# A change to a kernel

A Trainium2 kernel in Tile. Each change is traced through the code before it is run; then its result is given, and at the end why.

## The inputs

From the reference program:

~~~python
D_MODEL = 1024
BATCH = 1
SEQ = 2048
DEPTH = 1
DEC_BATCH = 8
DEC_SEQ = 1
PAST_LEN = 2048
PAGE_SIZE = 128
HEAD_DIM = 64
ATTN_HEADS = 8
ATTN_KV_HEADS = 2
WINDOW = 128
N_BUCKETS = 32
MAX_DISTANCE = 128
GLA_HEADS = 4
GLA_DK = 64
GLA_DV = 128
GLA_RANK = 16
GLA_TAU = 16.0
GLA_CHUNK = 64
ATTN_WIDTH = ATTN_HEADS * HEAD_DIM
GLA_WIDTH = GLA_HEADS * GLA_DV
MIX_WIDTH = ATTN_WIDTH + GLA_WIDTH
D_FF = -(-8 * D_MODEL // (3 * 256)) * 256
SPLIT_SIZES = (ATTN_WIDTH, ATTN_KV_HEADS * HEAD_DIM, ATTN_KV_HEADS * HEAD_DIM,
               GLA_HEADS * GLA_DK, GLA_HEADS * GLA_DK, GLA_WIDTH, GLA_WIDTH, GLA_RANK)
IN_WIDTH = sum(SPLIT_SIZES)
EPS = 1e-6
kernel_name = "hymba_swa_sink_gla_decode_step"
_drawn_inputs = setup_inputs
def setup_inputs(seed: int = 0) -> dict:
    key = jax.random.key(seed)
    ks = jax.random.split(key, 20)
    wb = min(WINDOW, PAST_LEN)
    def nrm(k, shape, scale):
        return scale * jax.random.normal(k, shape, jnp.float32)
    return {
        "x_prompt": nrm(ks[0], (BATCH, SEQ, D_MODEL), 1.0),
        "x_sample": nrm(ks[1], (DEC_BATCH, DEC_SEQ, D_MODEL), 1.0),
        "cache_k": nrm(ks[2], (DEPTH, DEC_BATCH, wb, ATTN_KV_HEADS, HEAD_DIM), 1.0),
        "cache_v": nrm(ks[3], (DEPTH, DEC_BATCH, wb, ATTN_KV_HEADS, HEAD_DIM), 1.0),
        "state_gla": nrm(ks[4], (DEPTH, DEC_BATCH, GLA_HEADS, GLA_DK, GLA_DV), 0.3),
        "attn_norm_g": 1.0 + nrm(ks[5], (DEPTH, D_MODEL), 0.1),
        "w_in": nrm(ks[6], (DEPTH, D_MODEL, IN_WIDTH), D_MODEL ** -0.5),
        "q_norm_g": 1.0 + nrm(ks[7], (DEPTH, HEAD_DIM), 0.1),
        "k_norm_g": 1.0 + nrm(ks[8], (DEPTH, HEAD_DIM), 0.1),
        "attn_sinks": nrm(ks[9], (DEPTH, ATTN_HEADS), 0.5),
        "rel_bias": nrm(ks[10], (N_BUCKETS, ATTN_HEADS), 0.5),
        "w_gla_gate2": nrm(ks[11], (DEPTH, GLA_RANK, GLA_HEADS * GLA_DK), GLA_RANK ** -0.5),
        "b_gla_gate": nrm(ks[12], (DEPTH, GLA_HEADS * GLA_DK), 0.1),
        "gla_norm_g": 1.0 + nrm(ks[13], (DEPTH, GLA_DV), 0.1),
        "w_o": nrm(ks[14], (DEPTH, MIX_WIDTH, D_MODEL), MIX_WIDTH ** -0.5),
        "ffn_norm_g": 1.0 + nrm(ks[15], (DEPTH, D_MODEL), 0.1),
        "w_gate": nrm(ks[16], (DEPTH, D_MODEL, D_FF), D_MODEL ** -0.5),
        "w_up": nrm(ks[17], (DEPTH, D_MODEL, D_FF), D_MODEL ** -0.5),
        "w_down": nrm(ks[18], (DEPTH, D_FF, D_MODEL), D_FF ** -0.5),
    }
def setup_inputs(seed=0):
    import zlib
    import numpy as np
    out = dict(_drawn_inputs(seed))
    spreads = {}
    factors = {'q_norm_g': 5.025, 'attn_sinks': 23.607}
    for name, (base, spread) in spreads.items():
        noise = np.random.default_rng([zlib.crc32(name.encode()), seed]).standard_normal(out[name].shape)
        drawn = base * np.exp(spread * noise) if base else spread * noise
        out[name] = jnp.asarray(drawn.astype(out[name].dtype))
    for name, factor in factors.items():
        out[name] = (out[name] * factor).astype(out[name].dtype)
    return out
~~~

## The kernel

This version passes the check below. Parts that the changes do not touch are left out, as marked.

~~~python
import math
from contextlib import ExitStack
import numpy as np
import concourse.bass as bass
import concourse.tile as tile
from concourse import mybir
from concourse.masks import make_identity
from concourse._compat import with_exitstack
F32 = mybir.dt.float32
F32R = mybir.dt.float32r
BF16 = mybir.dt.bfloat16
U8 = mybir.dt.uint8
# ... lines 13 to 15 left out
PSUM = bass.MemoryType.PSUM
DRAM = bass.MemoryType.DRAM
P = 128
D = 1024
KD = 8
NT = 2048
NB = NT // P
ND = 8
HD = 64
DFF = 2816
NF = DFF // P
IN_W = 2320
EPS = 1e-6
NEG = -1.0e30
# ... lines 30 to 37 stand in the diff
def hymba_kernel(ctx: ExitStack, tc: tile.TileContext, I, O, X=None, phases=3):
    nc = tc.nc
    X = X or {}
    def pool(stack, name, bufs, **kw):
        return stack.enter_context(tc.tile_pool(name=name, bufs=bufs, reuse_waits="tile", **kw))
    const = ctx.enter_context(tc.tile_pool(name="const", bufs=1))
    dram = ctx.enter_context(tc.tile_pool(name="dram", bufs=1, space=DRAM))
    small = ctx.enter_context(tc.tile_pool(name="small", bufs=6))
    ext_d = dram.tile([8, 384], F32, name="ext_d")
    nT_d = [dram.tile([P, 2, KD, 256], F32, name=f"nT_d{i}") for i in range(NB // 2)]
    mix_d = [dram.tile([P, 2, KD, P], F32, name=f"mix_d{i}") for i in range(NB)]
    lr_d = [dram.tile([16, 256], F32, name=f"lr_d{i}") for i in range(NB // 2)]
    vdec_d = dram.tile([ND, 512], F32, name="vdec_d")
    rdec_d = dram.tile([ND, 512], F32, name="rdec_d")
    r_d = [dram.tile([P, 512], F32, name=f"r_d{i}") for i in range(NB)]
    nc.scalar.preload_act_table_set("natural_log_exp_and_others")
    ident = const.tile([P, P], F32, name="ident")
    make_identity(nc, ident)
# ... lines 56 to 59 left out
    nTdec = const.tile([P, KD, 40], F32R, name="nTdec")
    mixdec = const.tile([P, KD, 40], F32R, name="mixdec")
    nc.gpsimd.memset(nTdec.bitcast(F32), 0.0)
    nc.gpsimd.memset(mixdec.bitcast(F32), 0.0)
    lrTdec = const.tile([16, ND], F32, name="lrTdec")
    w2 = const.tile([16, 256], F32, name="w2")
    gg = const.tile([P, 1], F32, name="gg")
    bT = const.tile([P, 2], F32, name="bT")
    nbT = const.tile([P, 2], F32, name="nbT")
    def split(h, l, src, eng=None):
        nc.scalar.copy(h, src)
        (eng or nc.vector).tensor_tensor(l, src, h.bitcast(F32), ALU.subtract)
    def fold(ps, w, pool):
        t = pool.tile([P, 512], F32, tag="rt", name="fold", bufs=1)[:ND]
        nc.scalar.copy(t[:, :w], ps[32:40, :w])
        nc.vector.tensor_tensor(t[:, :w], ps[0:ND, :w], t[:, :w], ALU.add)
        return t
    def mm3(ps, lh, ll, rh, rl, start, stop):
        nc.tensor.matmul(ps, lh, rh, start=start, stop=False)
        nc.tensor.matmul(ps, lh, rl, start=False, stop=False)
        nc.tensor.matmul(ps, ll, rh, start=False, stop=stop)
    def rstd(ss, n, scale, cols=1):
        v = small.tile([P, 32], F32, tag="rs_v", name="rs_v")
        r = small.tile([P, 32], F32, tag="rs_r", name="rs_r")
        nc.vector.tensor_scalar(v[:n, :cols], ss, scale, EPS, ALU.mult, ALU.add)
        nc.gpsimd.tensor_tensor(r[:n, :cols], v[:n, :cols], nhalf[:n, :cols], ALU.pow)
        return r[:n, :cols]
    def rstd_fast(ss, n, scale, cols):
        v = small.tile([P, 16], F32, tag="rf_v", name="rf_v")
        y = small.tile([P, 16], F32, tag="rf_y", name="rf_y")
        t = small.tile([P, 16], F32, tag="rf_t", name="rf_t")
        v, y, t = v[:n, :cols], y[:n, :cols], t[:n, :cols]
        nc.vector.tensor_scalar(v, ss, scale, EPS, ALU.mult, ALU.add)
        nc.scalar.activation(y, v, AF.Ln, scale=2.0 ** -44)
        nc.scalar.activation(y, y, AF.Exp, scale=-0.5, bias=lnb[:n])
        nc.vector.scalar_tensor_tensor(t, v, -0.5, y, ALU.mult, ALU.mult)
        nc.vector.tensor_tensor(t, t, y, ALU.mult)
        nc.vector.scalar_tensor_tensor(y, t, 1.5, y, ALU.add, ALU.mult)
        return y
    def norm_T(xt, n, gB, dst, junk, ps_pool, ps_tag, out=None):
        ss = small.tile([P, 1], F32, tag="ss", name="ss")
        nc.scalar.activation(junk, xt[:n].rearrange("p (k t) -> p k t", k=KD), AF.Square, accum_out=ss[:n])
        r = rstd(ss[:n], n, 1.0 / D)
        out = xt if out is None else out
        nc.vector.scalar_tensor_tensor(out[:n], xt[:n], r[:, 0:1], gB[:n], ALU.mult, ALU.mult)
        for hf in range(2):
            ps = ps_pool.tile([P, 512], F32, tag=ps_tag, name="ps_nT")
            for c in range(4):
                k = 4 * hf + c
                nc.tensor.transpose(ps[:, c * n:(c + 1) * n], out[:n, k * P:(k + 1) * P], ident[:n, :n])
            pv = ps[:, :4 * n].rearrange("p (c t) -> p c t", c=4)
            split(*dst(slice(4 * hf, 4 * hf + 4)), pv)
    with ExitStack() as ph:
        pc = pool(ph, "a_const", 1)
        sp = pool(ph, "a_s", 3)
        wl = pool(ph, "a_wl", 2)
# ... lines 116 to 118 left out
        wk = pool(ph, "a_wk", 2)
# ... lines 120 to 122 left out
        acc = pool(ph, "a_acc", 2, space=PSUM)
        trp = pool(ph, "a_tr", 2, space=PSUM)
        scp = pool(ph, "a_sc", 1, space=PSUM)
        ppp = pool(ph, "a_pp", 2, space=PSUM)
        aux = pool(ph, "a_aux", 1, space=PSUM)
# ... lines 128 to 138 left out
        def load_wq(k, nk):
            wr = stage().rearrange("p (k n) -> p k n", k=2)[:, :nk]
            nc.sync.dma_start(wr, w_in[:, k:k + nk, 0:512])
            split(WA[:, 0, k:k + nk, 0:512], WA[:, 1, k:k + nk, 0:512], wr)
        def load_wkv(k):
            wr = stage().rearrange("p (k n) -> p k n", k=4)
            nc.sync.dma_start(wr, w_in[:, k:k + 4, 512:768])
            split(WA[:, 0, k:k + 4, 512:768], WA[:, 1, k:k + 4, 512:768], wr)
        def load_lr():
            wr = sp.tile([P, KD, 16], F32, tag="S", name="wlr")
            nc.sync.dma_start(wr, w_in[:, :, 2304:2320])
            split(WA[:, 0, :, 768:784], WA[:, 1, :, 768:784], wr)
        def load_wr(k):
            wr = stage()
# ... lines 153 to 172 left out
            ps = acc.tile([P, 512], F32, tag="acc", name="ps_d")
# ... lines 174 to 178 left out
            ps = acc.tile([P, 512], F32, tag="acc", name="ps_dd")
# ... lines 180 to 222 left out
            nT = nTp.tile([P, 2, KD, P], F32R, tag="nT", name="nT")
# ... lines 224 to 233 left out
            ks = rp.tile([P, 272], F32, tag="ks", name="ks", bufs=2)
# ... lines 235 to 247 left out
            ps = trp.tile([P, 512], F32, tag="tr", name="ps_q")
# ... lines 249 to 256 left out
            ps = trp.tile([P, 512], F32, tag="tr", name="ps_k")
# ... lines 258 to 274 left out
        def attend(b):
# ... lines 276 to 283 left out
            S = []
# ... lines 285 to 316 left out
                po = aux.tile([P, 512], F32, tag="aux", name="po")
                for kt in kts:
                    ps = ppp.tile([P, 512], F32, tag="pp", name="ps_p")
# ... lines 320 to 331 left out
        def decode_a():
            with ExitStack() as decs:
# ... lines 334 to 348 left out
                pks = rp.tile([P, 272], F32, tag="ks", name="pks", bufs=2)
# ... lines 350 to 358 left out
                ps = aux.tile([P, 512], F32, tag="aux", name="ps_dq")
# ... lines 360 to 376 left out
                    ps = trp.tile([P, 512], F32, tag="tr", name="ps_dk")
# ... lines 378 to 391 left out
                ps = aux.tile([P, 512], F32, tag="aux", name="ps_sk")
# ... lines 393 to 396 left out
                ps = aux.tile([P, 512], F32, tag="aux", name="ps_dt")
# ... lines 398 to 408 left out
                ps = aux.tile([P, 512], F32, tag="aux", name="ps_dp")
# ... lines 410 to 413 left out
                ps = aux.tile([P, 512], F32, tag="aux", name="ps_do")
# ... lines 415 to 422 left out
                for v in range(2):
                    rows = slice(v * 64, (v + 1) * 64)
                    src = ps[rows, 0:64].rearrange("p (n h) -> p h n", h=8)[:, 4 * v:4 * v + 4, :]
                    split(mixdec[rows, 0:4, 0:ND], mixdec[rows, 0:4, 32:40], src)
        def make_bias():
            with tc.tile_pool(name="a_ext", bufs=1) as ep:
# ... lines 429 to 435 left out
                ps = aux.tile([P, 512], F32, tag="aux", name="ps_ext")
# ... lines 437 to 443 left out
                    ps = ppp.tile([P, 512], F32, tag="pp", name="ps_rev")
# ... lines 445 to 464 left out
        for b in range(NB):
            if b + 2 < NB:
                front(b + 2)
            if 1 < b + 1 < NB:
                project(b + 1)
                if b + 1 < NB - 2:
                    project_r(b + 1)
            attend(b)
            if b >= 1:
                next(dec, None)
            if b == 3:
                nc.sync.dma_start(gg, I["gla_norm_g"].rearrange("o d -> d o"))
                nc.sync.dma_start(w2, I["w_gla_gate2"][0])
                for p in range(2):
                    nc.sync.dma_start(bT[:, p:p + 1], I["b_gla_gate"][0:1, p * P:(p + 1) * P].rearrange("o d -> d o"))
                nc.gpsimd.tensor_scalar(nbT, bT, -1.0, None, ALU.mult)
                for nm_, cache in (("k_win_sample", "cache_k"), ("v_win_sample", "cache_v")):
                    nc.sync.dma_start(O[nm_][0, :, 0:P - 1].rearrange("n t h d -> n t (h d)"),
                                      I[cache][0, :, 1:P].rearrange("n t h d -> n t (h d)"))
        project_r(NB - 2)
# ... lines 485 to 494 stand in the diff
        v = wr.rearrange("p (k n) -> p k n", k=2)
        if k0 >= 4:
            return [(v, w_o[k0 * P:(k0 + 2) * P, cols].rearrange("(k p) n -> p k n", p=P))]
        return [(v[64 * h:64 * h + 64], w_o[h * 256 + k0 * 64:h * 256 + (k0 + 2) * 64, cols]
                 .rearrange("(k p) n -> p k n", p=64)) for h in range(2)]
    def add_h(h, n, dh, ps):
        hv = h[:n, dh * 512:(dh + 1) * 512]
        nc.vector.tensor_tensor(hv, ps[:n], hv, ALU.add)
        if n == ND:
# ... lines 504 to 510 stand in the diff
        wl = pool(ph, "b_wl", 2)
        dp = pool(ph, "b_dec", 1)
        lp = pool(ph, "b_lm", 1)
        gtp = pool(ph, "b_gt", 2)
# ... lines 515 to 520 stand in the diff
        acc = pool(ph, "b_acc", 2, space=PSUM)
        lvp = pool(ph, "b_lv", 2, space=PSUM)
        pop = pool(ph, "b_po", 1, space=PSUM)
        pstp = pool(ph, "b_pst", 1, space=PSUM)
        WV = wbv.tile([P, 2, KD, 512], F32R, name="WV")
        WQ1 = wq1.tile([P, 2 * KD * 256 + 128], F32R, name="WQ1")[:, 0:2 * KD * 256].rearrange("p (s k n) -> p s k n", s=2, k=KD // 2)
        W3 = wq0.tile([P, 2, KD // 2, 512], F32R, name="W3")
        def wq(i, k, nk=1):
            W = (W3, WQ1)[k // 4]
            return W[:, i, k % 4] if nk == 1 else W[:, i, k % 4:k % 4 + nk]
        def wv(i, k, nk=1):
            return WV[:, i, k] if nk == 1 else WV[:, i, k:k + nk]
        w_in = I["w_in"][0].rearrange("(k p) n -> p k n", p=P)
        def load_wv(k):
            wr = wraw.tile([P, 2, 512], F32, tag="wr", name="wrb")
            loads.append(nc.sync.dma_start(wr, w_in[:, k:k + 2, 1280:1792]))
            split(WV[:, 0, k:k + 2], WV[:, 1, k:k + 2], wr)
        loads = []
        with tc.tile_pool(name="b_stage", bufs=2, side="right", reuse_waits="tile") as stg:
            for k in range(KD):
                wr = stg.tile([P, 512], F32, tag="wr", name="wrq")
                loads.append(nc.sync.dma_start(wr, w_in[:, k, 768:1280]))
                split(wq(0, k), wq(1, k), wr)
        wraw = pool(ph, "b_wraw", 3, side="right")
# ... lines 545 to 572 left out
        def front_b(pp):
            W = 264 if pp == 0 else 256
            nT = zT[:, :, :, 0:264] if pp % 2 == 0 else zT[:, :, :, 264:520]
# ... lines 576 to 585 left out
            for o in range(4):
                ps = acc.tile([P, 512], F32, tag="acc", name="ps_qk")
                for k in range(KD):
                    cs = slice(o * P, (o + 1) * P)
# ... lines 590 to 597 left out
            def gates():
                la = gtp.tile([P, 528], F32, tag="la", name="la", bufs=1)
                t = gtp.tile([P, 528], F32, tag="Bt", name="Bt")
                def parts(x, p):
                    return [x[:, p * 256:(p + 1) * 256]] + ([x[:, 512 + p * ND:512 + (p + 1) * ND]] if pp == 0 else [])
                for p in range(2):
                    if p == 0 or pp == 0:
                        bank = acc.tile([P, 512], F32, tag="acc", name="ps_g")
# ... lines 606 to 622 left out
                    ps = acc.tile([P, 512], F32, tag="acc", name="ps_v")
# ... lines 624 to 650 left out
        def gla_b(pp):
# ... lines 652 to 693 left out
            ps = aux.tile([P, 512], F32, tag="aux", name="ps_d")
# ... lines 695 to 711 left out
            ps = aux.tile([P, 512], F32, tag="aux", name="ps_kd")
# ... lines 713 to 717 left out
            for c in range(2):
# ... lines 719 to 722 left out
                for p in range(2):
                    g = 2 * p + c
                    last = p == 1
# ... lines 726 to 747 left out
                ss = small.tile([P, 4], F32, tag="ss4", name="ss4")
# ... lines 749 to 756 left out
                ps = aux.tile([P, 512], F32, tag="aux", name="ps_m")
# ... lines 758 to 764 left out
        def decode_b():
# ... lines 766 to 778 left out
                    ps = aux.tile([P, 512], F32, tag="aux", name="ps_bo")
# ... lines 780 to 794 left out
            yield
            r = wl.tile([P, 512], F32, tag="r", name="rd", bufs=3)[:ND]
            nc.sync.dma_start(r, rdec_d)
            o2 = dp.tile([P, 32], F32, name="o2")
            nc.vector.tensor_tensor(o2, oT, oT, ALU.mult)
            ps = aux.tile([P, 512], F32, tag="aux", name="ps_b2")
            nc.tensor.matmul(ps[:, 0:32], ones, o2, start=True, stop=True)
            rr = rstd(ps[:, 0:32], P, 1.0 / P, 32)
            nc.vector.tensor_tensor(oT, oT, rr, ALU.mult)
            ps = aux.tile([P, 512], F32, tag="aux", name="ps_br")
            for hh in range(4):
                nc.tensor.transpose(ps[:, hh * ND:(hh + 1) * ND], r[:ND, hh * P:(hh + 1) * P], ident[:ND, :ND])
            mT = dp.tile([P, 4, ND], F32, name="mT")
# ... lines 808 to 852 stand in the diff
            gla_b(pp)
# ... lines 854 to 1031 stand in the diff
    n = np.maximum(dist, 0)
    nf = np.maximum(n, 1).astype(np.float32)
    large = 16 + (np.log(nf / 16) / np.float32(math.log(MAX_DISTANCE / 16)) * 16).astype(np.int32)
    bucket = np.where(n < 16, n, np.minimum(large, N_BUCKETS - 1))
    valid = (dist >= 0) & (dist < 128)
    t = np.zeros((33, 384), np.float32)
    t[bucket[valid], m[valid]] = 1.0
    t[32, ~valid] = NEG
    return t
def _lmask():
    s = np.arange(P)[:, None]
    cols = []
    for H in LEVELS:
        j = np.arange(64)[None, :] // H
        cols.append(((s // (2 * H)) == j) & ((s % (2 * H)) < H))
    return np.concatenate(cols, 1).astype(np.float32)
_INS = ["x_prompt", "x_sample", "cache_k", "cache_v", "state_gla", "attn_norm_g", "w_in", "q_norm_g", "k_norm_g",
        "attn_sinks", "rel_bias", "w_gla_gate2", "b_gla_gate", "gla_norm_g", "w_o", "ffn_norm_g", "w_gate", "w_up", "w_down"]
# ... lines 1050 to 1052 left out
def kernel(**inputs):
# ... lines 1054 to 1056 left out
    arrays, I, O = {}, {}, {}
    consts = {"c_onehot": _onehot(), "c_lmask": _lmask(), "c_flip": np.ascontiguousarray(np.eye(P, dtype=np.float32)[::-1])}
    for name in _INS + list(consts):
        a = np.ascontiguousarray(consts[name] if name in consts else inputs[name])
        arrays[f"in_{name}_dram"] = a
        I[name] = nc.dram_tensor(f"in_{name}_dram", a.shape, mybir.dt.from_np(a.dtype), kind="ExternalInput").ap()
    for name, shape in _OUTS:
        O[name] = nc.dram_tensor(f"out_{name}_dram", shape, F32, kind="ExternalOutput").ap()
# ... lines 1065 to 1068 left out
~~~

## The check

Each version is built for the chip and then run in the instruction-level simulator with its race detector on. The run must end, and the outputs must be finite and agree with the reference within bounds. A version can fail by a data race, a semaphore race, a deadlock, NaN or inf, wrong values, a read of memory that it has not written, or a refusal by the build. The simulator fills memory that was never written with NaN and refuses most reads of bytes that still belong to an earlier tile. Tile gives a tile its slot at its first write; tiles of one tag take their slots in the order in which the code first writes them, while other ready work may be reordered; a deadlock over slots is found when the kernel is built. The race detector takes semaphore waits and drains, with what follows from them, as order. Queue order serves between TensorE's matmuls and transposes, except in the row-tile case below; on another engine it does not order a compute instruction's write after an earlier compute instruction's read, whatever the distance. It also counts as data races, when nothing orders them, two engines on one PSUM bank and 32-partition quadrant, reads included; two matmuls from different row tiles of one tiling mode into one bank and quadrant; and two Pool instructions in which different Q7 cores both read or both write the same 16 partitions, the cores being counted from each operand's start partition. A wait on an engine's compute instruction covers its earlier compute instructions. Most reads of SBUF or PSUM bytes last written under another tensor's name are refused, padding included.

## Change 1, to the kernel above

~~~diff
--- before.py
+++ after.py
@@ -30,8 +30,11 @@
 N_BUCKETS = 32
 MAX_DISTANCE = 128
 LEVELS = (64, 32, 16, 8, 4, 2, 1)
-HALVES = ((0, 256), (256, 520))
-GROUPS = ((0, 8), (8, 16), (16, 22))
+NP = NF // 2
+GROUPS = ((0, 3), (3, 6), (6, 9), (9, 11))
+WIDTHS = (512, 516)
+PIECES = (((0, 512),), ((0, 258), (258, 516)))
+PRODS = ("P1", "P6", "P2", "P7", "P5", "P4", "P3")
 def bcast_rows(ap_1d, n, parts=P):
     return bass.AP(ap_1d.tensor, ap_1d.offset, [[0, parts], [1, n]])
 @with_exitstack
@@ -485,10 +488,11 @@
         project_r(NB - 1)
     if phases < 2:
         return dict(mix=mix_d, nT=nT_d, mixdec=mixdec)
-    late = pool(ctx, "late", 1, side="right")
-    zT = late.tile([P, 2, KD, 520], F32R, name="zT")
-    h_d = [dram.tile([P, D], F32, name=f"h_d{i}") for i in range(4)]
+    h_d = [dram.tile([P, D], F32, name=f"h_d{i}") for i in range(NB)]
     hdec_d = dram.tile([ND, D], F32, name="hdec_d")
+    zc_d = [[dram.tile([P, 2, KD // 2, WIDTHS[sb]], F32, name=f"zc_d{sb}_{q}") for q in PRODS] for sb in range(2)]
+    md_d = [[dram.tile([P, 4, 7, p1 - p0, P], F32, name=f"md_d{sb}_{g}") for g, (p0, p1) in enumerate(GROUPS)]
+            for sb in range(2)]
     w_o = I["w_o"][0]
     def load_wo(wr, k0, dh):
         cols = slice(dh * 512, dh * 512 + 512)
@@ -504,7 +508,6 @@
             nc.vector.tensor_tensor(hv, ps[32:40], hv, ALU.add)
         return hv
     with ExitStack() as ph:
-        wsp = pool(ph, "b_ws", 1)
         pad = pool(ph, "b_pad", 1)
         pc = pool(ph, "b_const", 1)
         bdp = pool(ph, "b_bd", 1)
@@ -515,6 +518,7 @@
         wbv = pool(ph, "b_wv", 1)
         qkp = pool(ph, "b_qk", 2)
         wk = pool(ph, "b_wk", 2)
+        zT = pool(ph, "b_nT", 1, side="right").tile([P, 2, KD, 520], F32R, name="zT")
         wq1 = pool(ph, "b_wq1", 1, side="right")
         wq0 = pool(ph, "b_wq0", 1, side="right")
         aux = pool(ph, "b_aux", 2, space=PSUM)
@@ -808,45 +812,6 @@
             nc.vector.tensor_tensor(mT, oT.rearrange("p (n h) -> p h n", h=4), ps[:, 0:32].rearrange("p (h n) -> p h n", h=4), ALU.mult)
             nc.vector.tensor_scalar(mT, mT, gg, None, ALU.mult)
             split(mixdec[:, 4:8, 0:ND], mixdec[:, 4:8, 32:40], mT)
-        def mixer_out_0():
-            ws = wsp.tile([P, 4 * D], F32, name="ws")
-            gBf = ws[:, 0:D]
-            nc.sync.dma_start(gBf, bcast_rows(I["ffn_norm_g"], D))
-            for i in range(4):
-                nc.sync.dma_start(zT[:, :, :, i * P:(i + 1) * P].bitcast(F32), mix_d[i])
-            for dh, W in enumerate((wq, wv)):
-                for k0 in range(0, KD, 2):
-                    wr = wraw.tile([P, 2, 512], F32, tag="wr", name="wro")
-                    for dst, src in load_wo(wr.rearrange("p k n -> p (k n)"), k0, dh):
-                        nc.sync.dma_start(dst, src)
-                    split(W(0, k0, 2), W(1, k0, 2), wr)
-            def product(ti):
-                c0, n = ti * P, P if ti < 4 else ND
-                h = ws[:, (1 + ti % 3) * D:(2 + ti % 3) * D]
-                nc.sync.dma_start(h[:n], I["x_prompt"][0, c0:c0 + P, :] if ti < 4 else I["x_sample"].rearrange("n o d -> (n o) d"))
-                for dh, W in enumerate((wq, wv)):
-                    ps = acc.tile([P, 512], F32, tag="acc", name="ps_wo")
-                    for k in range(KD):
-                        if ti < 4:
-                            mm3(ps, zT[:, 0, k, c0:c0 + n], zT[:, 1, k, c0:c0 + n], W(0, k), W(1, k), k == 0, k == KD - 1)
-                        else:
-                            for hl in range(2):
-                                nc.tensor.matmul(ps[:40], mixdec[:, k], W(hl, k), start=k == 0 and hl == 0,
-                                                 stop=k == KD - 1 and hl == 1)
-                    add_h(h, n, dh, ps)
-                nc.sync.dma_start(h_d[ti] if ti < 4 else hdec_d, h[:n])
-                return h
-            def normalise(ti, h):
-                c0, n = ti * P, P if ti < 4 else ND
-                z = wraw.tile([P, D], F32, tag="wr", name="z0")
-                junk = zT[:, 0, :, c0:c0 + n] if ti < 4 else z[:n].rearrange("p (k t) -> p k t", k=KD)
-                norm_T(h, n, gBf, lambda ks: (zT[:, 0, ks, c0:c0 + n], zT[:, 1, ks, c0:c0 + n]), junk, aux, "aux", out=z)
-            hs = {}
-            for step, ti in (("p", 0), ("p", 1), ("n", 0), ("p", 2), ("n", 1), ("p", 3), ("n", 2), ("p", 4), ("n", 3), ("n", 4)):
-                if step == "p":
-                    hs[ti] = product(ti)
-                else:
-                    normalise(ti, hs[ti])
         front_b(0)
         dec = decode_b()
         for pp in range(NB // 2):
@@ -854,178 +819,338 @@
             next(dec, None)
             if pp + 1 < NB // 2:
                 front_b(pp + 1)
-        mixer_out_0()
         for p in range(2):
             for h in range(2):
                 nc.sync.dma_start(O["gla_state_prompt"][0, 0, 2 * p + h], Sbd[64 * h:64 * h + 64, p, h * P:(h + 1) * P])
-    if phases < 3:
-        return dict(mix=mix_d, nT=nT_d, mixdec=mixdec)
+    cu = pool(ctx, "c_units", 7)
+    craw = pool(ctx, "c_raw", 4)
+    csum = pool(ctx, "c_sums", 4)
+    mdec = pool(ctx, "c_mdec", 1).tile([P, NF, ND], F32, name="mdec")
+    w_g, w_u, w_d = (I[n][0] for n in ("w_gate", "w_up", "w_down"))
+    def sub(out, a, b):
+        nc.vector.tensor_tensor(out, a, b, ALU.subtract)
+    def add(out, a, b):
+        nc.vector.tensor_tensor(out, a, b, ALU.add)
     with ExitStack() as ph:
-        pc = pool(ph, "c_const", 1)
-        wk = pool(ph, "c_wk", 2)
-        wh_p = pool(ph, "c_whl", 4)
-        wr_p = pool(ph, "c_wraw", 4)
-        midp = pool(ph, "c_mid", 9)
-        mixp = pool(ph, "c_mix", 4)
-        hp = pool(ph, "c_h", 8, side="right")
-        acc = pool(ph, "c_acc", 4, space=PSUM)
-        gu = pool(ph, "c_gu", 4, space=PSUM)
-        gBf = pc.tile([P, D], F32, name="gBc")
-        nc.sync.dma_start(gBf, bcast_rows(I["ffn_norm_g"], D))
-        hdec = pc.tile([P, D], F32, name="hdec")
-        yTd = pc.tile([P, KD, ND], F32, name="yTd")
-        w_g, w_u, w_d = (I[n][0] for n in ("w_gate", "w_up", "w_down"))
-        def unit(loads, w=1024):
-            wr = wr_p.tile([P, 1024], F32, tag="wr", name="wrc")
-            for dst, src in loads(wr):
-                nc.sync.dma_start(dst, src)
-            hl = wh_p.tile([P, 2, 1024], F32R, tag="hl", name="hl")
-            split(hl[:, 0, :w], hl[:, 1, :w], wr[:, :w])
-            return hl
-        def unit_wo(k0, dh):
-            return unit(lambda wr: load_wo(wr, k0, dh))
-        def unit_ff(w, f):
-            return unit(lambda wr: [(wr.rearrange("p (k n) -> p k n", k=KD),
-                                     w[:, f * P:(f + 1) * P].rearrange("(k p) n -> p k n", p=P))])
-        def unit_wd(f0, dh):
-            cols = slice(dh * 512, dh * 512 + 512)
-            return unit(lambda wr: [(wr.rearrange("p (k n) -> p k n", k=2),
-                                     w_d[f0 * P:(f0 + 2) * P, cols].rearrange("(k p) n -> p k n", p=P))])
-        def unit_wdT(f0, nf, dq):
-            cols = slice(dq * 256, dq * 256 + 256)
-            return unit(lambda wr: [(wr[:, :nf * 256].rearrange("p (k n) -> p k n", k=nf),
-                                     w_d[f0 * P:(f0 + nf) * P, cols].rearrange("(k p) n -> p k n", p=P))], nf * 256)
-        def natural(units, nk, lhs, toks, evac):
-            pss = [acc.tile([P, 512], F32, tag="acc", name="ps_nat") for _ in toks]
-            for u in range(nk):
-                hl = units(u)
-                order = [(ti, j) for j in range(2) for ti in range(len(toks))]
-                if u == nk - 1:
-                    order = [(ti, j) for ti in range(len(toks)) for j in range(2)]
-                for ti, j in order:
-                    first, last = u == 0 and j == 0, u == nk - 1 and j == 1
-                    wh, wl = hl[:, 0, j * 512:(j + 1) * 512], hl[:, 1, j * 512:(j + 1) * 512]
-                    mm3(pss[ti], *lhs(ti, 2 * u + j), wh, wl, first, last)
-                    if u == nk - 1 and j == 1:
-                        evac(ti, pss[ti])
-        def mixer_out(sb):
-            toks = [(i * P, P) for i in range(4)]
-            mixs, hs = [], []
-            for i in range(4):
+        wop = pool(ph, "m_wo", 1, side="right")
+        zp = pool(ph, "m_z", 2, side="right")
+        mixp = pool(ph, "m_mix", 2, side="right")
+        hp = pool(ph, "m_h", 3, side="right")
+        bp = pool(ph, "m_b", 1, side="right")
+        tp = pool(ph, "m_t", 1, side="right")
+        hlp = pool(ph, "m_hl", 4, side="right")
+        acc = pool(ph, "m_acc", 4, space=PSUM)
+        trp = pool(ph, "m_tr", 3, space=PSUM)
+        WO = wop.tile([P, 2, KD, D], F32R, name="WO")
+        gBf = zp.tile([P, D], F32, name="gBf", bufs=1)
+        for dh in range(2):
+            for k0 in range(0, KD, 2):
+                wr = craw.tile([P, 1024], F32, tag="raw", name="wro")
+                for dst, src in load_wo(wr, k0, dh):
+                    nc.sync.dma_start(dst, src)
+                cols = slice(dh * 512, dh * 512 + 512)
+                split(WO[:, 0, k0:k0 + 2, cols], WO[:, 1, k0:k0 + 2, cols], wr.rearrange("p (k n) -> p k n", k=2))
+            if dh == 0:
+                nc.sync.dma_start(gBf, bcast_rows(I["ffn_norm_g"], D))
+        def product(ti):
+            n = P if ti < NB else ND
+            h = hp.tile([P, D], F32, tag="h", name="h")
+            if ti < NB:
                 mt = mixp.tile([P, 2, KD, P], F32R, tag="mix", name="mt")
-                nc.sync.dma_start(mt.bitcast(F32), mix_d[4 * sb + i])
-                mixs.append(mt)
-                ht = hp.tile([P, D], F32, tag="h", name="ht")
-                nc.sync.dma_start(ht, I["x_prompt"][0, (4 * sb + i) * P:(4 * sb + i + 1) * P, :])
-                hs.append(ht)
+                nc.sync.dma_start(mt.bitcast(F32), mix_d[ti])
+                nc.sync.dma_start(h, I["x_prompt"][0, ti * P:(ti + 1) * P, :])
+            else:
+                nc.sync.dma_start(h[:n], I["x_sample"].rearrange("n o d -> (n o) d"))
             for dh in range(2):
-                natural(lambda u, dh=dh: unit_wo(2 * u, dh), 4,
-                        lambda ti, k: (mixs[ti][:, 0, k], mixs[ti][:, 1, k]), toks,
-                        lambda ti, ps, dh=dh: add_h(hs[ti], toks[ti][1], dh, ps))
-            for ti, (c0, n) in enumerate(toks):
-                z = wk.tile([P, D], F32, tag="z", name="z", bufs=1)
-                junk = zT[:, 0, :, c0:c0 + n]
-                norm_T(hs[ti], n, gBf, lambda ks, c0=c0, n=n: (zT[:, 0, ks, c0:c0 + n], zT[:, 1, ks, c0:c0 + n]), junk, gu, "gu", out=z)
-            st[sb] = (toks, hs)
-        def gate_up(sb, gi):
-            halves = HALVES if sb == 0 else [(0, 512)]
-            mids = []
-            for f in range(*GROUPS[gi]):
-                wg = unit_ff(w_g, f)
-                wu = unit_ff(w_u, f)
-                mid = midp.tile([P, 2, 520], F32R, tag="mid", name="mid")
-                for c0, c1 in halves:
-                    w = c1 - c0
-                    pg = gu.tile([P, 512], F32, tag="gu", name="pg")
-                    pu = gu.tile([P, 512], F32, tag="gu", name="pu")
-                    for wt, ps in ((wg, pg), (wu, pu)):
-                        for k in range(KD):
-                            ks = slice(k * P, (k + 1) * P)
-                            mm3(ps[:, :w], wt[:, 0, ks], wt[:, 1, ks], zT[:, 0, k, c0:c1], zT[:, 1, k, c0:c1],
-                                k == 0, k == KD - 1)
-                    sg = wk.tile([P, 512], F32, tag="sg", name="sg")
-                    nc.scalar.activation(sg[:, :w], pg[:, :w], AF.Silu)
-                    nc.vector.tensor_tensor(sg[:, :w], sg[:, :w], pu[:, :w], ALU.mult)
-                    split(mid[:, 0, c0:c1], mid[:, 1, c0:c1], sg[:, :w])
-                mids.append(mid)
-                if sb == 1:
-                    next(fin, None)
-            return mids
-        def down(sb, gi, mids):
-            toks, hs = st[sb]
-            f0, f1 = GROUPS[gi]
-            for dh in range(2):
-                def evac_y(ti, ps, dh=dh):
-                    hv = add_h(hs[ti], P, dh, ps)
-                    if gi == len(GROUPS) - 1:
-                        t0 = (4 * sb + ti) * P
-                        nc.sync.dma_start(O["y_prompt"][0, t0:t0 + P, dh * 512:(dh + 1) * 512], hv)
-                natural(lambda u, dh=dh: unit_wd(f0 + 2 * u, dh), (f1 - f0) // 2,
-                        lambda ti, k: (mids[k][:, 0, ti * P:(ti + 1) * P], mids[k][:, 1, ti * P:(ti + 1) * P]), toks, evac_y)
-        def down_0(gi, mids):
-            f0, f1 = GROUPS[gi]
-            nf = f1 - f0
-            for dq in range(4):
-                banks = [(dd, c0, c1) for dd in range(2) for c0, c1 in HALVES]
-                pss = [acc.tile([P, 512], F32, tag="acc", name="ps_yT") for _ in banks]
-                for u in range(0, nf, 4):
-                    nu = min(4, nf - u)
-                    hl = unit_wdT(f0 + u, nu, dq)
-                    order = [(bi, j) for j in range(nu) for bi in range(4)]
-                    if u + nu == nf:
-                        order = [(bi, j) for bi in range(4) for j in range(nu)]
-                    for bi, j in order:
-                        dd, c0, c1 = banks[bi]
-                        cs = slice(j * 256 + dd * P, j * 256 + dd * P + P)
-                        mid = mids[u + j]
-                        mm3(pss[bi][:, :c1 - c0], hl[:, 0, cs], hl[:, 1, cs], mid[:, 0, c0:c1], mid[:, 1, c0:c1],
-                            u + j == 0, u + j == nf - 1)
-                for (dd, c0, c1), ps in zip(banks, pss):
-                    db = 2 * dq + dd
-                    parts = [(yTs[dq][:, dd * 512 + c0:dd * 512 + c0 + 256], ps[:, 0:256])]
-                    if c1 == 520:
-                        parts.append((yTd[:, db], ps[:, 256:264]))
-                    for y, p in parts:
-                        if gi == 0:
-                            nc.vector.tensor_copy(y, p)
-                        else:
-                            nc.vector.tensor_tensor(y, p, y, ALU.add)
-        def finish_0():
-            for ti in range(5):
-                n = P if ti < 4 else ND
-                if ti < 4:
-                    h = wr_p.tile([P, D], F32, tag="wr", name="hy")
-                    nc.sync.dma_start(h, h_d[ti])
-                    dst = O["y_prompt"][0, ti * P:(ti + 1) * P, :]
+                cols = slice(dh * 512, dh * 512 + 512)
+                ps = acc.tile([P, 512], F32, tag="acc", name="ps_wo")
+                for k in range(KD):
+                    if ti < NB:
+                        mm3(ps, mt[:, 0, k], mt[:, 1, k], WO[:, 0, k, cols], WO[:, 1, k, cols], k == 0, k == KD - 1)
+                    else:
+                        for hl in range(2):
+                            nc.tensor.matmul(ps[:40], mixdec[:, k], WO[:, hl, k, cols], start=k == 0 and hl == 0,
+                                             stop=k == KD - 1 and hl == 1)
+                add_h(h, n, dh, ps)
+            nc.sync.dma_start(h_d[ti] if ti < NB else hdec_d, h[:n])
+            return h
+        def normalise(ti, h, bs):
+            n = P if ti < NB else ND
+            z = zp.tile([P, D], F32, tag="z", name="z")
+            ss = small.tile([P, 1], F32, tag="ss", name="ss")
+            nc.scalar.activation(z[:n], h[:n], AF.Square, accum_out=ss[:n])
+            r = rstd(ss[:n], n, 1.0 / D)
+            nc.vector.scalar_tensor_tensor(z[:n], h[:n], r[:, 0:1], gBf[:n], ALU.mult, ALU.mult)
+            for hf in range(2):
+                ps = trp.tile([P, 512], F32, tag="tr", name="ps_zT")
+                for c in range(4):
+                    k = 4 * hf + c
+                    nc.tensor.transpose(ps[:, c * n:(c + 1) * n], z[:n, k * P:(k + 1) * P], ident[:n, :n])
+                pv = ps[:, :4 * n].rearrange("p (c t) -> p c t", c=4)
+                if n == P:
+                    (nc.scalar.copy if hf else nc.vector.tensor_copy)(bs[hf], pv)
                 else:
-                    h = hdec
-                    dst = O["y_sample"].rearrange("n o d -> (n o) d")
-                for dh in range(2):
-                    ps = acc.tile([P, 512], F32, tag="acc", name="ps_y")
-                    for c in range(4):
-                        db = 4 * dh + c
-                        src = yTs[db // 2][:, (db % 2) * 512 + ti * P:(db % 2) * 512 + ti * P + P] if ti < 4 else yTd[:, db]
-                        nc.tensor.transpose(ps[:n, c * P:(c + 1) * P], src, ident)
-                    hv = h[:n, dh * 512:(dh + 1) * 512]
-                    nc.vector.tensor_tensor(hv, ps[:n], hv, ALU.add)
-                nc.sync.dma_start(dst, h[:n])
-                yield
+                    for j in range(2):
+                        nc.vector.tensor_copy(bs[2 * j + hf], pv[:, :, 4 * j:4 * j + 4])
+        def operands(sb, mt, b):
+            w = 132 if (sb, mt) == (1, 3) else P
+            b11, b21, b12, b22 = (x[:, :, :w] for x in b)
+            t1, t2, t3, t4 = (tp.tile([P, 4, 132], F32, tag=f"t{i}", name=f"t{i}")[:, :, :w] for i in range(4))
+            sub(t1, b12, b11)
+            sub(t2, b22, t1)
+            sub(t3, b22, b12)
+            sub(t4, b21, t2)
+            for q, src in enumerate((b11, t2, b21, t3, t1, t4, b22)):
+                hl = hlp.tile([P, 2, 4, 132], F32R, tag="hl", name="zhl")
+                split(hl[:, 0, :, :w], hl[:, 1, :, :w], src)
+                nc.gpsimd.dma_start(zc_d[sb][q][:, :, :, mt * P:mt * P + w], hl[:, :, :, :w].bitcast(F32))
+        tiles = [8 * sb + 4 * j + mt for sb in range(2) for mt in range(4) for j in range(2)]
+        tiles.insert(len(tiles) - 2, NB)
+        hs, bs = {}, {}
+        def after(ti):
+            if ti == NB:
+                normalise(ti, hs.pop(ti), [x[:, :, P:P + 4] for x in bs[1, 3]])
+                return
+            sb, j, mt = ti // 8, (ti % 8) // 4, ti % 4
+            normalise(ti, hs.pop(ti), [x[:, :, :P] for x in bs[sb, mt][2 * j:2 * j + 2]])
+            if j == 1:
+                operands(sb, mt, bs.pop((sb, mt)))
+        for i, ti in enumerate(tiles):
+            if ti == NB or (ti % 8 < 4 and (ti // 8, ti % 4) not in bs):
+                key = (1, 3) if ti == NB else (ti // 8, ti % 4)
+                bs[key] = [bp.tile([P, 4, 132], F32, tag=f"b{q}", name=f"b{q}", bufs=2) for q in range(4)]
+            hs[ti] = product(ti)
+            if i:
+                after(tiles[i - 1])
+        after(tiles[-1])
+    cy = pool(ctx, "c_out", 2)
+    def units(parts, sums):
+        a11, a12, a21, a22 = parts
+        s = sums(a11, a12, a21, a22)
+        for q, src in zip(PRODS, s):
+            hl = cu.tile([P, 2, 512], F32R, tag="hl", name="whl")
+            hi, lo = hl[:, 0], hl[:, 1]
+            if len(src.shape) == 3:
+                hi, lo = (x.rearrange("p (k n) -> p k n", k=src.shape[1]) for x in (hi, lo))
+            split(hi, lo, src)
+            yield hl
+    def sums_a(a11, a12, a21, a22):
+        yield a11
+        s1 = csum.tile([P, 512], F32, tag="s", name="s1").rearrange("p (k n) -> p k n", k=4)
+        s2 = csum.tile([P, 512], F32, tag="s", name="s2").rearrange("p (k n) -> p k n", k=4)
+        add(s1, a21, a22)
+        sub(s2, s1, a11)
+        yield s2
+        yield a12
+        s3 = csum.tile([P, 512], F32, tag="s", name="s3").rearrange("p (k n) -> p k n", k=4)
+        sub(s3, a11, a21)
+        yield s3
+        yield s1
+        yield a22
+        s4 = csum.tile([P, 512], F32, tag="s", name="s4").rearrange("p (k n) -> p k n", k=4)
+        sub(s4, a12, s2)
+        yield s4
+    def sums_b(b11, b12, b21, b22):
+        yield b11
+        t1 = csum.tile([P, 512], F32, tag="s", name="t1")
+        t2 = csum.tile([P, 512], F32, tag="s", name="t2")
+        sub(t1, b12, b11)
+        sub(t2, b22, t1)
+        yield t2
+        yield b21
+        t3 = csum.tile([P, 512], F32, tag="s", name="t3")
+        sub(t3, b22, b12)
+        yield t3
+        yield t1
+        t4 = csum.tile([P, 512], F32, tag="s", name="t4")
+        sub(t4, b21, t2)
+        yield t4
+        yield b22
+    BANK = {"P1": "a", "P2": "a", "P6": "b", "P7": "b", "P4": "b", "P5": "c", "P3": "c"}
+    class Strassen:
+        def __init__(self, ppool, width, pieces, tag, done):
+            self.pp, self.pieces, self.done = ppool, pieces, done
+            self.p1, self.u2, self.u3 = (cy.tile([P, 516], F32, tag=tag + x, name=tag + x) for x in ("p1", "u2", "u3"))
+            self.banks = {}
+        def bank(self, q, i):
+            key = BANK[q], i
+            if q in ("P1", "P6", "P5"):
+                self.banks[key] = self.pp.tile([P, 512], F32, tag=BANK[q], name="ps_" + BANK[q])
+            return self.banks[key]
+        def ready(self, q, i):
+            c0, c1 = self.pieces[i]
+            ps = self.banks[BANK[q], i][:, :c1 - c0]
+            p1, u2, u3 = (x[:, c0:c1] for x in (self.p1, self.u2, self.u3))
+            if q == "P1":
+                nc.scalar.copy(p1, ps)
+            elif q == "P6":
+                add(u2, ps, p1)
+            elif q == "P7":
+                add(u3, ps, p1)
+            elif q == "P5":
+                add(u3, ps, u3)
+                self.done("22", i, u3)
+            elif q == "P4":
+                add(p1, ps, p1)
+                self.done("21", i, p1)
+            elif q == "P3":
+                add(u2, ps, u2)
+                self.done("12", i, u2)
+            elif q == "P2":
+                self.done("11", i, ps)
+    with ExitStack() as ph:
+        zcp = pool(ph, "g_zc", 1, side="right")
+        pa = pool(ph, "g_ps", 3, space=PSUM)
+        class Ps:
+            def tile(self, shape, dt, tag, name):
+                return pa.tile(shape, dt, tag=tag, name=name, bufs={"a": 3, "b": 3, "c": 2}[tag])
+        def load_w(w, fp):
+            raws = []
+            for kh in range(2):
+                wr = craw.tile([P, 1024], F32, tag="raw", name="wrg").rearrange("p (k n) -> p k n", k=4)
+                nc.sync.dma_start(wr, w[kh * 512:(kh + 1) * 512, fp * 256:(fp + 1) * 256].rearrange("(k p) n -> p k n", p=P))
+                raws.append(wr)
+            r0, r1 = raws
+            return units((r0[:, :, 0:P], r1[:, :, 0:P], r0[:, :, P:], r1[:, :, P:]), sums_a)
+        def pair(sb, fp, zc):
+            W, pieces = WIDTHS[sb], PIECES[sb]
+            m11 = cy.tile([P, 516], F32, tag="m11", name="m11")
+            def gate_done(which, i, c):
+                c0, c1 = pieces[i]
+                out = m11[:, c0:c1] if which == "11" else c
+                nc.scalar.activation(out, c, AF.Silu)
+            sg = Strassen(Ps(), W, pieces, "g", gate_done)
+            su = None
+            def up_done(which, i, c):
+                c0, c1 = pieces[i]
+                m = {"11": m11, "22": sg.u3, "21": sg.p1, "12": sg.u2}[which][:, c0:c1]
+                nc.vector.tensor_tensor(m, c, m, ALU.mult)
+            su = Strassen(Ps(), W, pieces, "u", up_done)
+            def prod(st, q, hl):
+                z = zc[q]
+                hv = hl.rearrange("p s (k n) -> p s k n", k=4)
+                for i, (c0, c1) in enumerate(pieces):
+                    ps = st.bank(q, i)[:, :c1 - c0]
+                    for k in range(4):
+                        mm3(ps, hv[:, 0, k], hv[:, 1, k], z[:, 0, k, c0:c1], z[:, 1, k, c0:c1],
+                            q in ("P1", "P6", "P5") and k == 0, q in ("P2", "P4", "P3") and k == 3)
+                    st.ready(q, i)
+            ug, uu = load_w(w_g, fp), load_w(w_u, fp)
+            if len(pieces) == 1:
+                for q in PRODS:
+                    prod(sg, q, next(ug))
+                    prod(su, q, next(uu))
+            else:
+                for st, us in ((sg, ug), (su, uu)):
+                    for q in PRODS:
+                        prod(st, q, next(us))
+            m21, m12, m22 = (x[:, :W] for x in (sg.p1, sg.u2, sg.u3))
+            mm = m11[:, :W]
+            if sb == 1:
+                for f, j, m in ((0, 0, mm), (0, 1, m12), (1, 0, m21), (1, 1, m22)):
+                    nc.scalar.copy(mdec[:, 2 * fp + f, 4 * j:4 * j + 4], m[:, 512:516])
+            s1, s2, s3 = (x[:, :512] for x in (su.p1, su.u2, su.u3))
+            m11_, m21, m12, m22 = (x[:, :512] for x in (m11, sg.p1, sg.u2, sg.u3))
+            add(s1, m12, m22)
+            sub(s2, s1, m11_)
+            sub(s3, m11_, m12)
+            sub(m12, m21, s2)
+            g = next(g for g, (p0, p1) in enumerate(GROUPS) if p0 <= fp < p1)
+            for q, src in enumerate((m11_, s2, m21, s3, s1, m22, m12)):
+                nc.gpsimd.dma_start(md_d[sb][g][:, :, q, fp - GROUPS[g][0], :], src.rearrange("p (m t) -> p m t", m=4))
+        for sb in range(2):
+            zc = {}
+            for q, name in enumerate(PRODS):
+                zc[name] = zcp.tile([P, 2, 4, 516], F32R, tag=f"z{q}", name=f"z{q}")[:, :, :, :WIDTHS[sb]]
+                nc.sync.dma_start(zc[name].bitcast(F32), zc_d[sb][q])
+            for fp in range(NP):
+                pair(sb, fp, zc)
+    with ExitStack() as ph:
+        wdp = pool(ph, "d_w", 22, side="right")
+        mrp = pool(ph, "d_mr", 2, side="right")
+        dcp = pool(ph, "d_dec", 1)
+        pa = pool(ph, "d_ps", 3, space=PSUM)
+        class Pd:
+            def tile(self, shape, dt, tag, name):
+                return pa.tile(shape, dt, tag=tag, name=name, bufs={"a": 3, "b": 3, "c": 2}[tag])
+        hdec = dcp.tile([P, D], F32, name="hdec")
         nc.sync.dma_start(hdec[:ND], hdec_d)
-        yTs = []
-        for _ in range(4):
-            yT = hp.tile([P, D], F32, tag="h", name="yT")
-            yTs.append(yT)
-        st = {}
-        fin = finish_0()
-        for sb in range(4):
-            for gi in range(len(GROUPS)):
-                mids = gate_up(sb, gi)
-                if gi == len(GROUPS) - 1 and sb < 3:
-                    mixer_out(sb + 1)
-                if sb == 0:
-                    down_0(gi, mids)
-                else:
-                    down(sb, gi, mids)
+        mhl = dcp.tile([P, NF, 40], F32R, name="mhl")
+        nc.gpsimd.memset(mhl.bitcast(F32), 0.0)
+        split(mhl[:, :, 0:ND], mhl[:, :, 32:40], mdec)
+        def group(g):
+            p0, p1 = GROUPS[g]
+            npr = p1 - p0
+            last = g == len(GROUPS) - 1
+            us = []
+            for p in range(p0, p1):
+                raws = []
+                for f in range(2):
+                    wr = craw.tile([P, 1024], F32, tag="raw", name="wrd")
+                    nc.sync.dma_start(wr, w_d[(2 * p + f) * P:(2 * p + f + 1) * P, :])
+                    raws.append(wr)
+                r0, r1 = raws
+                uq = {}
+                b = (r0[:, 0:512], r0[:, 512:], r1[:, 0:512], r1[:, 512:])
+                for q, src in zip(PRODS, sums_b(*b)):
+                    hl = wdp.tile([P, 2, 512], F32R, tag="w", name="dhl")
+                    split(hl[:, 0], hl[:, 1], src)
+                    uq[q] = hl
+                us.append(uq)
+            for mi in range(8):
+                sb, mt = mi // 4, mi % 4
+                t0 = 8 * sb + mt
+                mr = mrp.tile([P, 7, 384], F32, tag="mr", name="mr")[:, :, :npr * P]
+                nc.sync.dma_start(mr, md_d[sb][g][:, mt].rearrange("p q r t -> p q (r t)"))
+                c11 = cy.tile([P, 516], F32, tag="m11", name="c11")[:, :512]
+                hq = {}
+                if last:
+                    for which in ("11", "22", "21", "12"):
+                        ti, dh = t0 + 4 * (which[0] == "2"), int(which[1] == "2")
+                        hq[which] = cy.tile([P, 516], F32, tag={"11": "up1", "22": "uu2", "21": "uu3", "12": "m11"}[which], name="hq")[:, :512]
+                        nc.sync.dma_start(hq[which], h_d[ti][:, dh * 512:(dh + 1) * 512])
+                def done(which, i, c):
+                    ti, dh = t0 + 4 * (which[0] == "2"), int(which[1] == "2")
+                    cols = slice(dh * 512, dh * 512 + 512)
+                    if last:
+                        add(hq[which], c, hq[which])
+                        nc.gpsimd.dma_start(O["y_prompt"][0, ti * P:(ti + 1) * P, cols], hq[which])
+                        return
+                    if which == "11":
+                        nc.scalar.copy(c11, c)
+                        c = c11
+                    nc.gpsimd.dma_start(h_d[ti][:, cols], c, accum_op=ALU.add)
+                st = Strassen(Pd(), 512, ((0, 512),), "g", done)
+                for q, name in enumerate(PRODS):
+                    hl = cu.tile([P, 2, 512], F32R, tag="hl", name="mhl_")
+                    split(hl[:, 0, :npr * P], hl[:, 1, :npr * P], mr[:, q])
+                    ps = st.bank(name, 0)
+                    for pi in range(npr):
+                        cs = slice(pi * P, (pi + 1) * P)
+                        w = us[pi][name]
+                        mm3(ps, hl[:, 0, cs], hl[:, 1, cs], w[:, 0], w[:, 1],
+                            name in ("P1", "P6", "P5") and pi == 0, name in ("P2", "P4", "P3") and pi == npr - 1)
+                    st.ready(name, 0)
+            def dmm(ps, f, q, start, stop):
+                for pi in range(npr):
+                    for hl in range(2):
+                        nc.tensor.matmul(ps[:40], mhl[:, 2 * (p0 + pi) + f], us[pi][q][:, hl],
+                                         start=start and pi == 0 and hl == 0, stop=stop and pi == npr - 1 and hl == 1)
+            pa_ = Pd().tile([P, 512], F32, "a", "ps_ea")
+            dmm(pa_, 0, "P1", True, False)
+            y0, y1 = hdec[:ND, 0:512], hdec[:ND, 512:]
+            for r in (slice(0, ND), slice(32, 40)):
+                nc.vector.tensor_tensor(y1, pa_[r], y1, ALU.add)
+            dmm(pa_, 1, "P2", False, True)
+            pc_ = Pd().tile([P, 512], F32, "c", "ps_ec")
+            dmm(pc_, 0, "P5", True, False)
+            dmm(pc_, 1, "P3", False, True)
+            for r in (slice(0, ND), slice(32, 40)):
+                nc.vector.tensor_tensor(y0, pa_[r], y0, ALU.add)
+                nc.vector.tensor_tensor(y1, pc_[r], y1, ALU.add)
+        for g in range(len(GROUPS)):
+            group(g)
+        nc.sync.dma_start(O["y_sample"].rearrange("n o d -> (n o) d"), hdec[:ND])
 def _onehot():
     m = np.arange(384)
     dist = 255 - m
~~~

### Trace

1. The diff in order, without judgement.
- Constants: `HALVES` goes; `NP = 11`, new `GROUPS`, `WIDTHS = (512, 516)`, `PIECES`, and `PRODS` in the order P1, P6, P2, P7, P5, P4, P3.
- After phase A: `zT` leaves pool `late`; `h_d` grows to 16; new DRAM tiles `zc_d`, `md_d`.
- Phase B: `b_ws` goes, `b_nT` on the right holds `zT`, `mixer_out_0` and its call go.
- New context pools: `c_units` 7, `c_raw` 4, `c_sums` 4, `c_mdec` 1.
- Block m: `WO`, `product`, `normalise`, `operands`; PSUM tags "acc" 4 and "tr" 3.
- `units`, `sums_a`, `sums_b`, `Strassen`, pool `c_out` 2 with seven tags.
- Block g: gate and up products; PSUM tags a 3, b 3, c 2.
- Block d: down projection, accumulating DMAs into `h_d`, decode rows.

2. Space in block m, in bytes per partition. `WO` 2·8·1024·4 = 65536; `zp` 3·4096 = 12288; `mixp` 16384; `hp` 12288; `bp` 4·2·2112 = 16896; `tp` 8448; `hlp` 4·4224 = 16896. Sum 148736. The context pools add 28672 + 16384 + 8192 + 704 = 53952, making 202688. The printed `const` tiles are about 4.2 KiB and the printed `small` tags about 3 KiB; lines 56 to 59 are left out (`nhalf` and `lnb` are not seen). The total is near 210.7 thousand of the about 208 KiB that the Trainium skill's SBUF page gives as usable. It appears to fit, by roughly 2 KiB, with the hidden constants unknown.

3. Space in blocks g and d. `cy` has tags m11, gp1, gu2, gu3, up1, uu2, uu3: 7·2·2080 = 29120 with padding. Block g adds 7·16512 = 115584, total 198656 before constants. Block d adds 22·4096 + 2·10752 + 4096 + 3520 = 119232, total 202304 before constants. Both are near or below block m, so no refusal follows. PSUM: block m takes 7 banks, blocks g and d 3 + 3 + 2 = 8, exactly the banks there are.

4. Block m, data. `load_wo(wr, k0, dh)` fills all of `wr`: two 64-row halves for `k0 < 4`, one DMA otherwise. `tiles` runs 0, 4, 1, 5, …, 11, 15, with 16 put before 11. At `ti = 16` the key (1, 3) is made, and tile 11 then finds it in `bs`. `normalise(16)` writes columns 128 to 131 of all four quarters: `bs[2*j + hf]` for j = 0, 1. `operands(1, 3)` runs only after tile 15, when those columns exist. `w = 132` covers them and 3·128 + 132 = 516 = `WIDTHS[1]`. Every DRAM element of `zc_d` is therefore written before block g loads it.

5. Algebra. The sums are s1 = a21+a22, s2 = s1−a11, s3 = a11−a21, s4 = a12−s2; t1 = b12−b11, t2 = b22−t1, t3 = b22−b12, t4 = b21−t2. `operands` gives (b11, t2, b21, t3, t1, t4, b22) in `PRODS` order, and `sums_a` gives (a11, s2, a12, s3, s1, a22, s4). These pair as Winograd's seven products. P4 has a22·(b21−t2), and `ready` adds bank b, P6+P7+P4, to P1; C21 is correct. Wrong values do not follow here.

6. PSUM groups. P1 starts bank a and is copied out, and P2 continues it without `start`; bank b goes P6, P7, P4; bank c goes P5, P3. In the interleaved case `sg` and `su` hold two of a's three slots, two of b's three and both of c's; each frees after its last product. Reading a partial sum mid-group is allowed by the Trainium skill's PSUM page when synchronised, and Tile tracks the accesses.

7. Slots of `csum`. The pool is `csum = pool(ctx, "c_sums", 4)`, and every sum uses `tag="s"`, whatever its name. For `sb = 0`, `PIECES[0]` has one piece, so this loop runs:
`prod(sg, q, next(ug))`
`prod(su, q, next(uu))`
Both generators are lazy and both draw from the same four slots. Can the first pair, `fp = 0`, proceed?
- P1: `ug` and `uu` yield a11. No slot taken.
- P6: `ug` writes s1 and s2, slots 1 and 2; `uu` writes its s1 and s2, slots 3 and 4.
- P2: both yield a12. No slot taken, none freed.
- P7: `ug` runs `sub(s3, a11, a21)`, the first write of a fifth tile.

8. Does any of the four come free before s3 of `ug`? The readers of s1 are `sub(s2, s1, a11)` and the split of the later `yield s1`, which serves P5. The readers of s2 are the P6 split and `sub(s4, a12, s2)`, which serves P3. The same holds for `uu`. So each of the four has a reader that the code places after P7, and all four stay held.

9. Could the scheduler run such a reader early? The P5 split of s1 writes a new `whl`, tag "hl" of `cu`. Tiles of one tag are first written in code order, and the `whl` for P7 of `ug` comes before it. That `whl` is written by `split(hi, lo, src)` with src = s3, which has no slot. The other route, `sub(s4, a12, s2)`, first writes a tile of tag "s" that follows s3 of `ug` in the same tag. Hence s3 waits for s1 or s2, the reader of s1 waits for the P7 unit, and the P7 unit waits for s3. The cycle closes, on every schedule. The seven `cu` slots do not help, since the order of first writes binds and not their count.

10. The count elsewhere. With two pieces (`sb = 1`) the generators run one after the other: s1, s2, s3, s4 need at most four. `sums_b` in block d also runs one at a time, with t1 to t4 in four slots. Only the interleaved branch has six live at most (s1, s2, s3 twice), and five are already needed at s3 of `ug`.

11. Remaining places, briefly. `craw` holds two raws for each weight, 4 in all, exactly what a pair needs. `mdec` is filled for `fp` 0 to 10 before `mhl` reads it. The accumulating DMAs issue from `nc.gpsimd`, as the DMA page requires, and each repeat on `h_d` is a tracked DRAM dependency. For `last`, `c11` is never written and takes no slot.

12. Weighing. The space in step 2 is tight but appears to fit, with some constants hidden. No race or value fault was found. The slot cycle in steps 7 to 9 depends only on printed lines and is met at the first pair of block g. The forecast is a deadlock over the slots of `c_sums`, found when the kernel is built.

Verdict before the run: it deadlocks (chance of passing: 5 in 100).

### Result

The version deadlocked.

~~~text
DeadlockException: Deadlock detected!
Tile wrg_10453 (needed by I-10454, InstDMACopy from kernel.py::1011) is waiting for a slot of tag 'raw' of pool 'c_raw' (bufs=4); all of that tag's slots are held by wrg_10175, wrg_10177, wrg_10179, wrg_10181.
Tile s3_10291 (needed by I-10292, InstTensorTensor from kernel.py::831) is waiting for a slot of tag 's' of pool 'c_sums' (bufs=4); all of that tag's slots are held by s1_10217, s1_10238, s2_10218, s2_10239.
Tile z0_13226 (needed by I-13227, InstDMACopy from kernel.py::1065) is waiting for a slot of tag 'z0' (without tag= or offset=, a tile's tag is its name) of pool 'g_zc' (bufs=1); all of that tag's slots are held by z0_10154.
Tile z1_13228 (needed by I-13229, InstDMACopy from kernel.py::1065) is waiting for a slot of tag 'z1' (without tag= or offset=, a tile's tag is its name) of pool 'g_zc' (bufs=1); all of that tag's slots are held by z1_10156.
Tile z2_13230 (needed by I-13231, InstDMACopy from kernel.py::1065) is waiting for a slot of tag 'z2' (without tag= or offset=, a tile's tag is its name) of pool 'g_zc' (bufs=1); all of that tag's slots are held by z2_10158.
Tile z3_13232 (needed by I-13233, InstDMACopy from kernel.py::1065) is waiting for a slot of tag 'z3' (without tag= or offset=, a tile's tag is its name) of pool 'g_zc' (bufs=1); all of that tag's slots are held by z3_10160.
Tile z4_13234 (needed by I-13235, InstDMACopy from kernel.py::1065) is waiting for a slot of tag 'z4' (without tag= or offset=, a tile's tag is its name) of pool 'g_zc' (bufs=1); all of that tag's slots are held by z4_10162.
Tile z5_13236 (needed by I-13237, InstDMACopy from kernel.py::1065) is waiting for a slot of tag 'z5' (without tag= or offset=, a tile's tag is its name) of pool 'g_zc' (bufs=1); all of that tag's slots are held by z5_10164.
[cut]
~~~

## Trying a fix

Steps 7 to 9 already found this fault: `s3_10291`, first written by `sub(s3, a11, a21)`, waits in tag 's' of `c_sums` (bufs=4), held by `s1_10217`, `s2_10218`, `s1_10238` and `s2_10239`. A repair must supply a fifth slot inside block g.

~~~diff
--- before.py
+++ after.py
@@ -825,5 +825,4 @@
     cu = pool(ctx, "c_units", 7)
     craw = pool(ctx, "c_raw", 4)
-    csum = pool(ctx, "c_sums", 4)
     mdec = pool(ctx, "c_mdec", 1).tile([P, NF, ND], F32, name="mdec")
     w_g, w_u, w_d = (I[n][0] for n in ("w_gate", "w_up", "w_down"))
@@ -1000,4 +999,5 @@
                 self.done("11", i, ps)
     with ExitStack() as ph:
+        csum = pool(ph, "g_sums", 5)
         zcp = pool(ph, "g_zc", 1, side="right")
         pa = pool(ph, "g_ps", 3, space=PSUM)
@@ -1067,4 +1067,5 @@
                 pair(sb, fp, zc)
     with ExitStack() as ph:
+        csum = pool(ph, "d_sums", 4)
         wdp = pool(ph, "d_w", 22, side="right")
         mrp = pool(ph, "d_mr", 2, side="right")
~~~

With five slots, s3 of `ug` gets one, its P7 split frees it for s3 of `uu`, and the P5 splits free s1 for both s4 tiles. The `whl` order then closes no cycle. Block g grows to 200704 bytes before constants, block d keeps 202304, and block m loses 8192. Space should hold if the left-out constants are small. A hidden fault in block d, or in values never run so far, is the larger risk. Chance of passing: 72 in 100.

The patched version stopped with an error in the simulator.

~~~text
RuntimeError: Attempt to read from psum tensor ps_a_10186 but that data is in the middle of an accumulation group. 
~~~

### A second try, on top of the first

The first fault is gone: the build finished, and a fault that it hid now shows. The simulator refuses a read of `ps_a_10186` inside an open accumulation group. In `prod`, P1 takes `start` at `k == 0` but `stop` falls only to P2, P4 and P3, yet `ready` reads bank a after P1, by `nc.scalar.copy(p1, ps)`. Banks b and c are likewise read after P6, P7 and P5. The same slip stands in block d's product loop and in `dmm(pa_, 0, "P1", True, False)`. Here each product that is read is to close its group. The patch gives every such product its own `start` and `stop` and carries the shared sums in `p1`, `u2` and `u3`, so that nothing rests on resuming a stopped group.

~~~diff
--- before.py
+++ after.py
@@ -986,6 +986,8 @@
                 add(u2, ps, p1)
             elif q == "P7":
-                add(u3, ps, p1)
+                add(u3, ps, u2)
+                nc.scalar.copy(p1, u3)
             elif q == "P5":
+                add(u2, ps, u2)
                 add(u3, ps, u3)
                 self.done("22", i, u3)
@@ -997,5 +999,6 @@
                 self.done("12", i, u2)
             elif q == "P2":
-                self.done("11", i, ps)
+                add(p1, ps, p1)
+                self.done("11", i, p1)
     with ExitStack() as ph:
         csum = pool(ph, "g_sums", 5)
@@ -1034,5 +1037,5 @@
                     for k in range(4):
                         mm3(ps, hv[:, 0, k], hv[:, 1, k], z[:, 0, k, c0:c1], z[:, 1, k, c0:c1],
-                            q in ("P1", "P6", "P5") and k == 0, q in ("P2", "P4", "P3") and k == 3)
+                            k == 0, k == 3)
                     st.ready(q, i)
             ug, uu = load_w(w_g, fp), load_w(w_u, fp)
@@ -1131,5 +1134,5 @@
                         w = us[pi][name]
                         mm3(ps, hl[:, 0, cs], hl[:, 1, cs], w[:, 0], w[:, 1],
-                            name in ("P1", "P6", "P5") and pi == 0, name in ("P2", "P4", "P3") and pi == npr - 1)
+                            pi == 0, pi == npr - 1)
                     st.ready(name, 0)
             def dmm(ps, f, q, start, stop):
@@ -1139,9 +1142,10 @@
                                          start=start and pi == 0 and hl == 0, stop=stop and pi == npr - 1 and hl == 1)
             pa_ = Pd().tile([P, 512], F32, "a", "ps_ea")
-            dmm(pa_, 0, "P1", True, False)
+            dmm(pa_, 0, "P1", True, True)
             y0, y1 = hdec[:ND, 0:512], hdec[:ND, 512:]
             for r in (slice(0, ND), slice(32, 40)):
+                nc.vector.tensor_tensor(y0, pa_[r], y0, ALU.add)
                 nc.vector.tensor_tensor(y1, pa_[r], y1, ALU.add)
-            dmm(pa_, 1, "P2", False, True)
+            dmm(pa_, 1, "P2", True, True)
             pc_ = Pd().tile([P, 512], F32, "c", "ps_ec")
             dmm(pc_, 0, "P5", True, False)
~~~

Every read now follows a stopped group. C11 is P1+P2; after P7 both `u3` and `p1` hold P1+P6+P7, to which P5 and P4 add; `u2` collects P1, P6, P5 and P3. `p1` is free for the copy because P2 comes before P7. No slot or byte is added. The risk left is an error bound, or a fault in block d that the stop hid. Chance of passing: 77 in 100.

The patched version passed the check.

The run confirms that both faults are gone and that the values stay within bounds; the patched version was not run on a chip. The patch cures the slot fault, and cures the group fault for the check. In the product loops of blocks g and d it gives up carrying P1 into P2, P6 through P4 and P5 into P3 inside PSUM, and in `dmm` P1 into P2, at the price of further adds and a copy. The first try's "must" was too strong: running the two generators one after the other, as the two-piece branch does, needs only four slots by the count of step 10. Whether closing the groups alone would have passed is not shown.

## Why change 1 failed

The deciding rule has two halves. Tiles of one tag are first written in code order, which is in the check's text; a slot stays held until its tile's last access, which is how Tile releases a tile. Before the change no sums existed: `unit` split each raw weight directly, so no tag had to hold sums across two interleaved streams.

The second fault has another rule: for matmuls issued as in `mm3` and `dmm`, the simulator refuses a read of PSUM data whose accumulation group has begun and has not had its `stop`. That rule comes from the run's message. The Trainium skill's PSUM page says that the chip allows a synchronised read of a partial sum in mid-group and that the last flag has no observable effect there, so here the objection is the checker's. The replaced blocks kept to the rule without help: `natural` called `evac` only after the last matmul, and `down_0` and `gate_up` read their banks after the closing one.

On a chip. The build stops while the instructions are being ordered, so no program exists and nothing reaches a chip.

The trace in hindsight. Steps 7 to 9 decided it.

Step 10 counts one too many for the interleaved branch. `units` splits s3 of `ug` before it yields, so that tile's last read comes before `uu` writes its own s3, and in code order the two are never held together. Both P5 splits of s1 come before either s4 is written. The most that code order holds is therefore five (s1 and s2 twice, and one s3), and five slots close no cycle, as the patched version shows.

Step 2 also adds wrongly: 202688 with its own 4.2 KiB and 3 KiB is about 210.1 thousand, which leaves nearer 3 KiB than 2. Its doubt over the hidden constants rested on left-out lines; neither the messages nor the passing run shows a refusal for space, though the tries moved the sums out of block m. Step 6 rested the reads of unstopped groups on the PSUM page and on Tile's tracking. That describes the chip, but the check is stricter: the first try's run was refused at such a read. Step 12's finding of no other fault was therefore too wide for the check.

To carry over. When lazy generators that draw from one tag are interleaved, add up the tiles of all of them that still have a later reader at each step, and compare the sum with the tag's slots before the next first write. Where the slots are all held, ask of each holder whether a later reader of it must itself wait for that write, through a tag's order or through data; if so for every one, it is a deadlock. Then check that each PSUM bank has had its `stop` before another engine reads it, since the simulator refuses what the chip may allow.
